# A change to a kernel

A Trainium2 kernel in Tile for eight cores. Each change is traced through the code before it is run; then its result is given, and at the end why.

## The inputs

From the reference program:

~~~python
D_MODEL = 1024
BATCH = 1
SEQ = 512
DEPTH = 2
CHUNK = 64
N_META = 16
SSM_GROUP = 16
SSM_GROUPS = D_MODEL // SSM_GROUP
SSM_STATE = 64
SSM_DT_MIN = 1e-3
SSM_DT_MAX = 1e-1
N_HEADS = 16
N_KV_HEADS = 4
HEAD_DIM = 64
Q_PER_KV = N_HEADS // N_KV_HEADS
WINDOW = 128
WINDOW_CHUNKS = WINDOW // CHUNK
QKV_DIM = (N_HEADS + 2 * N_KV_HEADS) * HEAD_DIM
D_FF = -(-8 * D_MODEL // (3 * 256)) * 256
RMS_EPS = 1e-5
NEG_INF = -1e30
kernel_name = "interleaved_s5_swa_sink_hybrid"
_drawn_inputs = setup_float32
def setup_float32(seed: int = 0) -> dict:
    key = jax.random.key(0)
    ks = jax.random.split(key, 24)
    n_ssm = (DEPTH + 1) // 2
    n_att = DEPTH // 2
    f32 = jnp.float32
    nrm = lambda k, shape, s: jax.random.normal(k, shape, f32) * s
    n_idx = jnp.arange(SSM_STATE, dtype=f32)
    return {
        "x": nrm(ks[0], (BATCH, SEQ, D_MODEL), 1.0),
        "meta_tokens": nrm(ks[1], (N_META, D_MODEL), 1.0),
        "ln_mix": 1.0 + nrm(ks[2], (DEPTH, D_MODEL), 0.02),
        "ln_ffn": 1.0 + nrm(ks[3], (DEPTH, D_MODEL), 0.02),
        "ssm_lam_re": -0.5 + nrm(ks[4], (n_ssm, SSM_GROUPS, SSM_STATE), 0.01),
        "ssm_lam_im": math.pi * n_idx[None, None, :] + nrm(ks[5], (n_ssm, SSM_GROUPS, SSM_STATE), 0.01),
        "ssm_log_dt": jax.random.uniform(ks[6], (n_ssm, SSM_GROUPS), f32,
                                         minval=math.log(SSM_DT_MIN), maxval=math.log(SSM_DT_MAX)),
        "ssm_b_re": nrm(ks[7], (n_ssm, SSM_GROUPS, SSM_STATE, SSM_GROUP), (2 * SSM_GROUP) ** -0.5),
        "ssm_b_im": nrm(ks[8], (n_ssm, SSM_GROUPS, SSM_STATE, SSM_GROUP), (2 * SSM_GROUP) ** -0.5),
        "ssm_c_re": nrm(ks[9], (n_ssm, SSM_GROUPS, SSM_GROUP, SSM_STATE), SSM_STATE ** -0.5),
        "ssm_c_im": nrm(ks[10], (n_ssm, SSM_GROUPS, SSM_GROUP, SSM_STATE), SSM_STATE ** -0.5),
        "ssm_d": nrm(ks[11], (n_ssm, D_MODEL), 1.0),
        "ssm_w_glu_a": nrm(ks[12], (n_ssm, D_MODEL, D_MODEL), D_MODEL ** -0.5),
        "ssm_w_glu_b": nrm(ks[13], (n_ssm, D_MODEL, D_MODEL), D_MODEL ** -0.5),
        "attn_w_qkv": nrm(ks[14], (n_att, D_MODEL, QKV_DIM), D_MODEL ** -0.5),
        "attn_b_qkv": nrm(ks[15], (n_att, QKV_DIM), 0.02),
        "attn_sinks": nrm(ks[16], (n_att, N_HEADS), 0.5),
        "attn_w_o": nrm(ks[17], (n_att, N_HEADS * HEAD_DIM, D_MODEL), (N_HEADS * HEAD_DIM) ** -0.5),
        "attn_b_o": nrm(ks[18], (n_att, D_MODEL), 0.02),
        "ffn_w_gate": nrm(ks[19], (DEPTH, D_MODEL, D_FF), D_MODEL ** -0.5),
        "ffn_w_up": nrm(ks[20], (DEPTH, D_MODEL, D_FF), D_MODEL ** -0.5),
        "ffn_w_down": nrm(ks[21], (DEPTH, D_FF, D_MODEL), D_FF ** -0.5),
        "ln_f": 1.0 + nrm(ks[22], (D_MODEL,), 0.02),
    }
def setup_float32(seed=0):
    import zlib
    import numpy as np
    out = dict(_drawn_inputs(seed))
    spreads = {}
    factors = {'ln_mix': 5.061,
     'ln_ffn': 2.93,
     'ssm_lam_re': 64.0,
     'attn_b_qkv': 2.863,
     'attn_sinks': 64.0,
     'attn_b_o': 19.821,
     'ln_f': 7.964}
    for name, (base, spread) in spreads.items():
        noise = np.random.default_rng([zlib.crc32(name.encode()), seed]).standard_normal(out[name].shape)
        drawn = base * np.exp(spread * noise) if base else spread * noise
        out[name] = __import__('jax').numpy.asarray(drawn.astype(out[name].dtype))
    for name, factor in factors.items():
        out[name] = (out[name] * factor).astype(out[name].dtype)
    return out
def setup_inputs():
    return {k: jnp.asarray(v).astype(jnp.bfloat16) for k, v in setup_float32(0).items()}
~~~

## The kernel

This version passes the check below. Parts that the changes do not touch are left out, as marked.

~~~python
import math
import concourse.bass as bass
from concourse import mybir
ALL = ("core_a", "core_b", "hbm")
G8 = [list(range(8))]
BF = mybir.dt.bfloat16
F32 = mybir.dt.float32
HF = mybir.dt.float16
AF = mybir.ActivationFunctionType
OP = mybir.AluOpType
AX = mybir.AxisListType
D = 1024
T = 8
NCH = 66
HALF = ((0, 34), (34, 32))
TOK = ((0, 272), (272, 256))
FT = ((0, 128), (128, 128), (256, 96))
EPS = 1e-5
MAGIC = 12582912.0
def input_shard_spec():
    return {
        "x": (None, None, ALL),
        "meta_tokens": (None, ALL),
        "ln_mix": (None, ALL),
        "ln_ffn": (None, ALL),
        "ssm_lam_re": (None, ALL, None),
        "ssm_lam_im": (None, ALL, None),
        "ssm_log_dt": (None, ALL),
        "ssm_b_re": (None, ALL, None, None),
        "ssm_b_im": (None, ALL, None, None),
        "ssm_c_re": (None, ALL, None, None),
        "ssm_c_im": (None, ALL, None, None),
        "ssm_d": (None, ALL),
        "ssm_w_glu_a": (None, None, ALL),
        "ssm_w_glu_b": (None, None, ALL),
        "attn_sinks": (None, ALL),
        "attn_w_o": (None, None, ALL),
        "attn_b_o": (None, ALL),
# ... lines 39 to 45 stand in the diff
    shape = list(ap.shape)
    shape[axis] = n
    return ap.to_broadcast(shape)
def kernel(tc, ins, outs):
    nc = tc.nc
    from contextlib import ExitStack
    with ExitStack() as st:
        sb = st.enter_context(tc.sbuf_pool(name="sb", bufs=1))
        wk = st.enter_context(tc.sbuf_pool(name="wk", bufs=2))
        ps = st.enter_context(tc.psum_pool(name="ps", bufs=8))
        build(tc, nc, ins, outs[0], sb, wk, ps)
def build(tc, nc, ins, out, sb, wk, psp):
    pe, ve, ac, po, sy = nc.tensor, nc.vector, nc.scalar, nc.gpsimd, nc.sync
    def S(shape, dt, name):
        return sb.tile(shape, dt, name=name)
    def W(shape, dt, tag, bufs=None):
        return wk.tile(shape, dt, name=tag, tag=tag, **({"bufs": bufs} if bufs else {}))
    def X(shape, dt, name, tag):
        return sb.tile(shape, dt, name=name, tag=tag)
    def P(shape, dt, name):
        return psp.tile(shape, dt, name=name, tag="ps")
    def tt(eng, o, a, b, op):
        return eng.tensor_tensor(out=o, in0=a, in1=b, op=op)
    def ts(eng, o, a, s1, s2, op0, op1=OP.bypass):
        return eng.tensor_scalar(out=o, in0=a, scalar1=s1, scalar2=s2, op0=op0, op1=op1)
    def stt(o, a, s, b, op0, op1):
        return ve.scalar_tensor_tensor(out=o, in0=a, scalar=s, in1=b, op0=op0, op1=op1)
    def act(o, i, f, **k):
        return ac.activation(out=o, in_=i, func=f, **k)
    def mm(o, l, r, start, stop):
        return pe.matmul(o, l, r, start=start, stop=stop)
    xs = S([NCH, T, 128], BF, "xs")
    lam = S([8, 2, 2, 64], BF, "lam")
    ldt = S([128, 8], BF, "ldt")
    braw = S([128, 2, 8, 16], BF, "braw")
    craw = S([128, 2, 2, 64], BF, "craw")
    rows = S([128, 2, 128], BF, "rows")
    cols = S([128, 8], BF, "cols")
    sy.dma_start(out=xs[2:NCH], in_=ins["x"][0].rearrange("(c t) d -> c t d", t=T))
    ac.dma_start(out=xs[0:2], in_=ins["meta_tokens"].rearrange("(c t) d -> c t d", t=T))
    for i, nm in enumerate(("ssm_lam_re", "ssm_lam_im")):
        eng = (sy, ac)[i]
        eng.dma_start(out=lam[:, i], in_=bc(ins[nm][0], 1, 2))
    po.dma_start(out=ldt[:], in_=ins["ssm_log_dt"][0].partition_broadcast(128))
    for i, nm in enumerate(("ssm_b_re", "ssm_b_im")):
        src = ins[nm][0].rearrange("g n p -> n g p")
        (sy, ac)[i].dma_start(out=braw[64 * i:64 * i + 64, 0], in_=src)
        (ac, sy)[i].dma_start(out=braw[64 - 64 * i:128 - 64 * i, 1], in_=src)
    for i, nm in enumerate(("ssm_c_re", "ssm_c_im")):
        src = ins[nm][0].rearrange("g p n -> (g p) n")
        po.dma_start(out=craw[:, 0, i], in_=src)
        po.dma_start(out=craw[:, 1, 1 - i], in_=src)
    po.dma_start(out=rows[:, 0], in_=ins["ln_mix"][0].partition_broadcast(128))
    po.dma_start(out=rows[:, 1], in_=ins["ssm_d"][0].partition_broadcast(128))
    wglu = S([128, 2, 8, 128], BF, "wglu")
# ... lines 101 to 110 stand in the diff
        sy.dma_start(out=wdn[l][:, 0:2], in_=ins["ffn_w_down"][l, 0:256].rearrange("(k p) f -> p k f", p=128))
        sy.dma_start(out=wdn[l][0:96, 2], in_=ins["ffn_w_down"][l, 256:352])
    for i, nm in enumerate(("ssm_w_glu_a", "ssm_w_glu_b")):
        sy.dma_start(out=wglu[:, i], in_=ins[nm][0].rearrange("(k p) f -> p k f", p=128))
    col = lambda ap: ap.unsqueeze(1)
    sy.dma_start(out=cols[:, 0:1], in_=col(ins["ln_ffn"][0]))
    sy.dma_start(out=cols[:, 1:2], in_=col(ins["ln_mix"][1]))
    sy.dma_start(out=cols[:, 2:3], in_=col(ins["ln_ffn"][1]))
    load_ffn(0)
    pid = sy.partition_id()
    wqkv = ins["attn_w_qkv"][0].rearrange("(k p) f -> p k f", p=128)
# ... lines 122 to 140 stand in the diff
                     fill=0.0, base=0, channel_multiplier=1)
    ident = wide[:, 0:128]
    id16 = S([128, 128], HF, "id16")
    po.tensor_copy(id16[:], ident)
    blk = S([128, 128], BF, "blk")
    po.memset(blk[:], 1.0 / D)
    po.affine_select(out=blk[:], in_=blk[:], pattern=[[-16, 8], [0, 16]], compare_op=OP.is_ge,
                     fill=0.0, base=0, channel_multiplier=1)
    po.affine_select(out=blk[:], in_=blk[:], pattern=[[16, 8], [0, 16]], compare_op=OP.is_ge,
                     fill=0.0, base=15, channel_multiplier=-1)
    NK = 82
    kt = S([128, NK], F32, "kt")
    po.iota(kt[:, 0:8], pattern=[[-1, 8]], base=7, channel_multiplier=0, allow_small_or_imprecise_dtypes=True)
    po.iota(kt[:, 8:16], pattern=[[1, 8]], base=1, channel_multiplier=0, allow_small_or_imprecise_dtypes=True)
    po.iota(kt[:, 16:82], pattern=[[8, 66]], base=-8, channel_multiplier=0, allow_small_or_imprecise_dtypes=True)
    onec = S([128, 1], BF, "onec")
    po.memset(onec[:], 1.0 / D)
    one8 = S([8, 128], BF, "one8")
    po.memset(one8[:], 1.0)
    sgn = S([128, 1], F32, "sgn")
    po.memset(sgn[0:64], -1.0)
    po.memset(sgn[64:128], 1.0)
    nsgn = S([128, 1], F32, "nsgn")
    po.memset(nsgn[0:64], 1.0)
    po.memset(nsgn[64:128], -1.0)
    halfpi = S([128, 1], F32, "halfpi")
    po.memset(halfpi[:], math.pi / 2)
    epst = S([128, 1], F32, "epst")
    po.memset(epst[:], EPS)
    colf = S([128, 8], F32, "colf")
    xT = P([128, 8, NCH], BF, "xT")
    xg = S([NCH, 8, T, 16], BF, "xg")
    xv = xs[:].rearrange("c t (g p) -> c g t p", g=8)
    ve.tensor_copy(xg[:, 0:5], xv[:, 0:5])
    ac.copy(xg[:, 5:8], xv[:, 5:8])
    for g in range(8):
        pe.transpose(xT[:, g], xg[:, g].rearrange("c t p -> c (t p)"), wide[0:NCH, 0:NCH])
    sq = S([128, 8, NCH], BF, "sq")
    act(sq[:], xT[:], AF.Square)
    pss = P([128, NCH], F32, "pss")
    for g in range(8):
        mm(pss[:], blk[:], sq[:, g], g == 0, g == 7)
    ss0 = S([128, NCH], F32, "ss0")
    ac.copy(ss0[:], pss[:])
    ss0g = S([128, 8, NCH], F32, "ss0g")
    with tc.collective(replica_groups=G8, shared_outs=[ss0g[:]], sems=1, stream="A") as cc:
        inc = cc.remote_dma_broadcast_einops(ss0g[:], ss0[:], remote_sem=cc.sems[0], repeat="R p f -> S p R f")
        cc.wait_inc(cc.sems[0], inc, acquire=[ss0g[:]])
    h0 = S([128, NCH, T], BF, "h0")
    hT = P([128, T, NCH], BF, "hT")
    for t in range(T):
        pe.transpose(hT[:, t], xs[:, t], wide[0:NCH, 0:NCH])
    ac.copy(h0[:], hT[:].rearrange("p t c -> p c t"))
    plam = P([128, 2, 8], BF, "plam")
    for i in range(2):
        pe.transpose(plam[:, i], lam[:, i], wide[0:8, 0:8])
    lre = S([128, 8], F32, "lre")
    ts(ve, lre[:], plam[:, 0], -1e-4, None, OP.min)
    lim = S([128, 8], F32, "lim")
    ve.tensor_copy(lim[:], plam[:, 1])
    dtt = S([128, 8], F32, "dtt")
    act(dtt[:], ldt[:], AF.Exp)
    f1 = S([128, 8], F32, "f1")
    stt(f1[:], lim[:], 1.0 / (2 * math.pi), dtt[:], OP.mult, OP.mult)
    a1 = S([128, 8], F32, "a1")
    tt(ve, a1[:], lre[:], dtt[:], OP.mult)
    ph = S([128, 8, NK], F32, "ph")
    tt(ve, ph[:], bc(f1[:], 2, NK), bc(kt[:], 1, 8), OP.mult)
    am = S([128, 8, 16], F32, "am")
    tt(ve, am[:], bc(a1[:], 2, 16), bc(kt[:, 0:16], 1, 8), OP.mult)
    mag = S([128, 8, 16], F32, "mag")
    act(mag[:], am[:], AF.Exp)
    rr = S([128, 8, NK], F32, "rr")
    ts(ve, rr[:], ph[:], MAGIC, -MAGIC, OP.add, OP.add)
    tt(ve, ph[:], ph[:], rr[:], OP.subtract)
    stt(rr[:], ph[:], -1.0, ph[:], OP.mult, OP.max)
    sn = S([128, 8, NK], F32, "sn")
    act(sn[:], ph[:], AF.Sin, scale=6.283185)
    cs = S([128, 8, NK], F32, "cs")
    act(cs[:], rr[:], AF.Sin, scale=-6.283185, bias=halfpi[:])
# ... lines 221 to 229 left out
    tt(po, den[:], den[:], t0[:], OP.add)
    ve.reciprocal(den[:], den[:])
# ... lines 232 to 236 left out
    ts(ve, nre[:], Lre[:, :, 8], -1.0, None, OP.add)
# ... lines 238 to 242 left out
    tt(ve, cre[:], cre[:], t1[:], OP.add)
    t2 = S([128, 8], F32, "t2")
    tt(ve, cim[:], nim, qre[:], OP.mult)
    tt(ve, t2[:], nre[:], qim[:], OP.mult)
    tt(ve, cim[:], cim[:], t2[:], OP.subtract)
    gain = rows[:, 0].rearrange("p (g c) -> p g c", g=8)
    BA = S([128, 8, 16], F32, "BA")
    BB = S([128, 8, 16], F32, "BB")
    tt(po, BA[:], braw[:, 0], gain, OP.mult)
    tt(po, BB[:], braw[:, 1], gain, OP.mult)
    ts(po, BB[:], BB[:], sgn[:], None, OP.mult)
    cA = S([128, 8, 16], F32, "cA")
    cB = S([128, 8, 16], F32, "cB")
    u1 = S([128, 8, 16], F32, "u1")
    u2 = S([128, 8, 16], F32, "u2")
    tt(ve, cA[:], BA[:], bc(cre[:], 2, 16), OP.mult)
    tt(ve, u1[:], BB[:], bc(cim[:], 2, 16), OP.mult)
    tt(ve, cA[:], cA[:], u1[:], OP.add)
    tt(ve, cB[:], BB[:], bc(cre[:], 2, 16), OP.mult)
    tt(ve, u2[:], BA[:], bc(cim[:], 2, 16), OP.mult)
    tt(ve, cB[:], cB[:], u2[:], OP.subtract)
    W1 = S([128, 8, T, 16], HF, "W1")
    W2 = S([128, 8, T, 16], HF, "W2")
    tt(ve, W1[:], bc(cA[:], 2, T), bc(Lre[:, :, 0:8], 3, 16), OP.mult)
    tt(ve, W2[:], bc(cB[:], 2, T), bc(Lim[:, :, 0:8], 3, 16), OP.mult)
    pc = P([128, 2, 128], BF, "pc")
    for i in range(2):
        pe.transpose(pc[:, i], craw[:, i], ident)
    CA = S([128, 8, 16], F32, "CA")
    CB = S([128, 8, 16], F32, "CB")
    C16 = S([128, 8, 16], HF, "C16")
    ts(ve, CA[:], pc[:, 0].rearrange("p (g c) -> p g c", g=8), nsgn[:], None, OP.mult)
    ts(ve, CB[:], pc[:, 1].rearrange("p (g c) -> p g c", g=8), -1.0, None, OP.mult)
    po.tensor_copy(C16[:], CA[:])
    Wst = S([128, 8, 128], HF, "Wst")
    Wsw = S([128, 8, 128], HF, "Wsw")
    for hf in range(2):
        pw = P([128, 4, 128], F32, "pw")
        for i in range(4):
            g = hf * 4 + i
            mm(pw[:, i], W1[:, g].rearrange("n t p -> n (t p)"), ident, True, False)
            mm(pw[:, i], W2[:, g].rearrange("n t p -> n (t p)"), ident, False, True)
        gs = slice(hf * 4, hf * 4 + 4)
        ac.copy(Wst[:, gs], pw[:])
        ac.copy(Wsw[:, gs, 0:64], pw[:, :, 64:128])
        ac.mul(out=Wsw[:, gs, 64:128], in_=pw[:, :, 0:64], mul=-1.0)
    pg = P([128, 8, 16], F32, "pgk")
    for g in range(8):
        mm(pg[:, g], W1[:, g].rearrange("n t p -> n (t p)"), C16[:, g], True, False)
        mm(pg[:, g], W2[:, g].rearrange("n t p -> n (t p)"), C16[:, g], False, True)
    K16 = S([128, 8, 16], HF, "K16")
    ac.copy(K16[:], pg[:])
    dg = S([128, 128], F32, "dg")
    tt(po, dg[:], rows[:, 0], rows[:, 1], OP.mult)
    dgr = W([128, 8, T, 16], F32, "vv", 2)
    tt(po, dgr[:], bc(dg[:].rearrange("p (g c) -> p g c", g=8), 2, T),
       bc(ident.rearrange("p (t c) -> p t c", t=T), 1, 8), OP.mult)
    M = S([128, 8, T, 16], HF, "M")
    for hf in range(2):
        pm = P([128, 4, 8, 16], F32, "pm")
        for i in range(4):
            t = hf * 4 + i
            mm(pm[:, i], wide[:, 16 * (7 - t):16 * (7 - t) + 128], K16[:], True, True)
        tsl = slice(hf * 4, hf * 4 + 4)
        tt(ve, M[:, :, tsl], pm[:].rearrange("p t g c -> p g t c"), dgr[:, :, tsl], OP.add)
    E1 = S([128, 8, T, 16], HF, "E1")
    E2 = S([128, 8, T, 16], HF, "E2")
    LreE, LimE = bc(Lre[:, :, 8:16], 3, 16), bc(Lim[:, :, 8:16], 3, 16)
    v1 = W([128, 8, T, 16], F32, "vv", 2)
    v2 = W([128, 8, T, 16], F32, "vv", 2)
    v3 = W([128, 8, T, 16], F32, "vv", 2)
    v4 = W([128, 8, T, 16], F32, "vv", 2)
    tt(ve, v1[:], bc(CA[:], 2, T), LreE, OP.mult)
    tt(po, v2[:], bc(CB[:], 2, T), LimE, OP.mult)
    tt(ve, E1[:], v1[:], v2[:], OP.add)
    tt(po, v3[:], bc(CB[:], 2, T), LreE, OP.mult)
    tt(ve, v4[:], bc(CA[:], 2, T), LimE, OP.mult)
    tt(ve, E2[:], v3[:], v4[:], OP.subtract)
    rate = S([128, 8, 35], F32, "rate")
    po.memset(rate[:], 0.0)
# ... lines 323 to 329 stand in the diff
    act(rs0[:], rs0[:], AF.Exp, scale=-0.5)
    u = S([128, 8, NCH], HF, "u")
    tt(ve, u[:], xT[:], bc(rs0[:], 1, 8), OP.mult)
    carry = None
    gsend = []
    for h in range(2):
        c0, n = HALF[h]
        wd = 35 if h == 0 else 32
        p1 = P([128, 8, wd - 1], F32, "p1")
        p2 = P([128, 8, wd - 1], F32, "p2")
        for g in range(8):
            rhs = u[:, g, c0:c0 + wd - 1]
            mm(p1[:, g], Wst[:, g], rhs, True, True)
            mm(p2[:, g], Wsw[:, g], rhs, True, True)
        cst = cs[:, :, 16 + c0:16 + c0 + wd]
        snt = sn[:, :, 16 + c0:16 + c0 + wd]
        b = S([128, 8, wd], F32, f"b{h}")
        b2 = W([128, 8, wd - 1], F32, "b2")
        s = S([128, 8, wd], F32, f"s{h}")
        tt(ve, b[:, :, 1:wd], p1[:], cst[:, :, 1:wd], OP.mult)
        tt(ve, b2[:], p2[:], snt[:, :, 1:wd], OP.mult)
        tt(ve, b[:, :, 1:wd], b[:, :, 1:wd], b2[:], OP.add)
        if h == 0:
            po.memset(b[:, :, 0:1], 0.0)
        else:
            ve.tensor_copy(b[:, :, 0:1], carry)
        r = rate if h == 0 else rateB
        ve.tensor_tensor_scan(out=s[:].rearrange("p g c -> p (g c)"), data0=r[:].rearrange("p g c -> p (g c)"),
                              data1=b[:].rearrange("p g c -> p (g c)"), initial=0.0, op0=OP.mult, op1=OP.add)
        carry = s[:, :, 34:35] if h == 0 else None
        q1 = S([128, 8, n], HF, f"q1{h}")
        q2 = S([128, 8, n], HF, f"q2{h}")
        tt(ve, q1[:], s[:, :, 0:n], cst[:, :, 0:n], OP.mult)
        tt(ve, q2[:], s[:, :, 0:n], snt[:, :, 0:n], OP.mult)
        gl = S([n, T, 8, 16], HF, f"gl{h}")
        for k in range(2):
            py = P([n, 4, T, 16], F32, "py")
            for i in range(4):
                g = k * 4 + i
                mm(py[:, i], u[:, g, c0:c0 + n], M[:, g], True, False)
                mm(py[:, i], q1[:, g], E1[:, g], False, False)
                mm(py[:, i], q2[:, g], E2[:, g], False, True)
            act(gl[:, :, k * 4:k * 4 + 4].rearrange("p t g c -> p g t c"), py[:], AF.Gelu_apprx_tanh)
        pt = P([128, T, n], HF, "pt")
        for t in range(T):
            pe.transpose(pt[:, t], gl[:, t], id16[0:n, 0:n])
        gs_ = S([128, n, T], HF, f"gs{h}")
# ... lines 377 to 645 stand in the diff
~~~

## The check

Each version is built for the chip and then run in the instruction-level simulator with its race detector on. The run must end, and the outputs must be finite and agree with the reference within bounds. A version can fail by a data race, a semaphore race, a deadlock, NaN or inf, wrong values, a read of memory that it has not written, or a refusal by the build. The simulator fills memory that was never written with NaN and refuses most reads of bytes that still belong to an earlier tile. Tile gives a tile its slot at its first write; tiles of one tag take their slots in the order in which the code first writes them, while other ready work may be reordered; a deadlock over slots is found when the kernel is built.

## Change 1, to the kernel above

~~~diff
--- before.py
+++ after.py
@@ -39,7 +39,6 @@
         "ffn_w_gate": (None, None, ALL),
         "ffn_w_up": (None, None, ALL),
         "ffn_w_down": (None, ALL, None),
-        "ln_f": (ALL,),
     }
 def bc(ap, axis, n):
     ap = ap.unsqueeze(axis)
@@ -101,10 +100,9 @@
     wgu = [S([128, 2, 8, 352], BF, f"wgu{l}") for l in range(2)]
     wdn = [S([128, 3, D], BF, f"wdn{l}") for l in range(2)]
     wq = S([128, 8, 128], BF, "wq")
-    wk2 = S([128, 8, 2, 64], BF, "wk2")
-    wv2 = S([128, 8, 2, 64], BF, "wv2")
+    wkv = S([128, 8, 2, 64], BF, "wkv")
     wo = S([128, 8, 128], BF, "wo")
-    lnf = S([128, 128], BF, "lnf")
+    lnf = S([32, D], BF, "lnf")
     def load_ffn(l):
         for i, nm in enumerate(("ffn_w_gate", "ffn_w_up")):
             sy.dma_start(out=wgu[l][:, i], in_=ins[nm][l].rearrange("(k p) f -> p k f", p=128))
@@ -122,19 +120,17 @@
     sy.dma_start(out=wq[:], in_=wqkv[:, :, bass.ds(pid * 128, 128)])
     kvo = (pid // 2) * 64
     for j in range(2):
-        sy.dma_start(out=wk2[:, :, j], in_=wqkv[:, :, bass.ds(kvo + 1024, 64)])
-        sy.dma_start(out=wv2[:, :, j], in_=wqkv[:, :, bass.ds(kvo + 1280, 64)])
+        sy.dma_start(out=wkv[:, :, j], in_=wqkv[:, :, bass.ds(kvo + 1024 + 256 * j, 64)])
     bqkv = ins["attn_b_qkv"][0].unsqueeze(1)
     sy.dma_start(out=cols[:, 3:4], in_=bqkv[bass.ds(pid * 128, 128)])
     for j in range(2):
         h = slice(64 * j, 64 * j + 64)
-        sy.dma_start(out=cols[h, 4:5], in_=bqkv[bass.ds(kvo + 1024, 64)])
-        sy.dma_start(out=cols[h, 5:6], in_=bqkv[bass.ds(kvo + 1280, 64)])
+        sy.dma_start(out=cols[h, 4:5], in_=bqkv[bass.ds(kvo + 1024 + 256 * j, 64)])
         sy.dma_start(out=cols[h, 7:8], in_=ins["attn_sinks"][0:1, j:j + 1].to_broadcast([64, 1]))
     sy.dma_start(out=cols[:, 6:7], in_=col(ins["attn_b_o"][0]))
     sy.dma_start(out=wo[:], in_=ins["attn_w_o"][0].rearrange("(k p) f -> p k f", p=128))
     load_ffn(1)
-    sy.dma_start(out=lnf[:], in_=ins["ln_f"][:].partition_broadcast(128))
+    sy.dma_start(out=lnf[:], in_=ins["ln_f"][:].partition_broadcast(32))
     wide = S([128, 240], BF, "wide")
     po.memset(wide[:], 1.0)
     po.affine_select(out=wide[:], in_=wide[:], pattern=[[-1, 240]], compare_op=OP.is_equal,
@@ -323,7 +319,8 @@
     po.tensor_copy(rate[:, :, 1:35], mag[:, :, 15:16].to_broadcast([128, 8, 34]))
     rateB = S([128, 8, 32], F32, "rateB")
     po.tensor_copy(rateB[:], rate[:, :, 0:32])
-    ve.tensor_copy(colf[:], cols[:])
+    ve.tensor_copy(colf[:, 0:5], cols[:, 0:5])
+    ve.tensor_copy(colf[:, 6:8], cols[:, 6:8])
     rs0 = S([128, NCH], F32, "rs0")
     ve.tensor_reduce(out=rs0[:], in_=ss0g[:].rearrange("p r c -> p c r"), axis=AX.X, op=OP.add)
     act(rs0[:], rs0[:], AF.Ln, bias=epst[:])
@@ -377,269 +374,327 @@
         ve.tensor_copy(gs_[:], pt[:].rearrange("p t c -> p c t"))
         gsend.append(gs_)
     streams = ("A", "B")
-    def allgather(h, pairs):
-        outs_ = [o for o, _, _ in pairs]
-        with tc.collective(replica_groups=G8, shared_outs=outs_, sems=len(pairs), stream=streams[h]) as cc:
-            for (o, i, pat), sem in zip(pairs, cc.sems):
-                inc = cc.remote_dma_broadcast_einops(o, i, remote_sem=sem, repeat=pat)
+    AGP = "R p f -> S p R f"
+    def exchange(m, triples, how="repeat"):
+        with tc.collective(replica_groups=G8, shared_outs=[o for o, _, _ in triples], sems=len(triples),
+                           stream=streams[m]) as cc:
+            for (o, i, pat), sem in zip(triples, cc.sems):
+                inc = cc.remote_dma_broadcast_einops(o, i, remote_sem=sem, **{how: pat})
                 cc.wait_inc(sem, inc, acquire=[o])
-    def alltoall(h, o, i):
-        with tc.collective(replica_groups=G8, shared_outs=[o], sems=1, stream=streams[h]) as cc:
-            inc = cc.remote_dma_broadcast_einops(o, i, remote_sem=cc.sems[0], rearrange="R p S f -> S p R f")
-            cc.wait_inc(cc.sems[0], inc, acquire=[o])
-    AGP = "R p f -> S p R f"
-    def send_normed(h, hres, n, lncol, key):
-        hs = S([128, n], HF, f"hs{key}{h}")
-        ts(ve, hs[:], hres, colf[:, lncol:lncol + 1], None, OP.mult)
-        s2 = S([128, n], BF, f"s2{key}{h}")
-        act(s2[:], hres, AF.Square)
+    NT = [n for _, n in TOK]
+    M0 = [n - 256 for n in NT]
+    g_, h1, h2, h3, hg, sg, R_, part, rcv, qb, pend = ([None, None] for _ in range(11))
+    kT = S([128, 528], HF, "kT")
+    vT = S([128, 528], HF, "vT")
+    vm = S([16, 64], HF, "vm")
+    sink = colf[:, 7:8]
+    for m in range(2):
+        qb[m] = S([128, 4, 128], HF, f"qb{m}")
+        po.memset(qb[m][:], 0.0)
+    selp = S([128, 48], HF, "selp")
+    po.memset(selp[:], 0.0)
+    self32 = S([128, 16], F32, "self32")
+    ve.tensor_reduce(out=self32[:], in_=ident.rearrange("k (r p) -> k p r", r=8), axis=AX.X, op=OP.add)
+    ve.tensor_copy(selp[:, 16:32], self32[:])
+    vpid = ve.partition_id()
+    def send_g(m):
+        g_[m] = X([128, 8, NT[m]], HF, f"gg{m}", f"X0{m}")
+        exchange(m, [(g_[m][:], gsend[m][:].rearrange("p c t -> p (c t)"), AGP)])
+    def glu_mm(m):
+        pa = P([128, NT[m]], F32, "pa")
+        pb = P([128, NT[m]], F32, "pb")
+        for k in range(8):
+            mm(pb[:], wglu[:, 1, k], g_[m][:, k], k == 0, k == 7)
+        for k in range(8):
+            mm(pa[:], wglu[:, 0, k], g_[m][:, k], k == 0, k == 7)
+        pend[m] = (pa, pb)
+    def glu_ep(m):
+        n = NT[m]
+        pa, pb = pend[m]
+        th = W([128, n], F32, "th")
+        tq = W([128, n], F32, "gt")
+        act(th[:], pb[:], AF.Exp, scale=-1.0)
+        ts(ve, th[:], th[:], 1.0, None, OP.add)
+        ve.reciprocal(th[:], th[:])
+        tt(ve, tq[:], pa[:], th[:], OP.mult)
+        h1[m] = S([128, n], F32, f"h1{m}")
+        tt(ve, h1[m][:], tq[:], h0[:, HALF[m][0]:HALF[m][0] + HALF[m][1]].rearrange("p c t -> p (c t)"), OP.add)
+    def send_h(m, res, lncol, key):
+        n = res[m].shape[1]
+        hs = S([128, n], HF, f"hs{key}{m}")
+        ts(ve, hs[:], res[m][:], colf[:, lncol:lncol + 1], None, OP.mult)
+        s2 = S([128, n], BF, f"s2{key}{m}")
+        act(s2[:], res[m][:], AF.Square)
         pr = P([1, n], F32, "pr")
         mm(pr[:], onec[:], s2[:], True, True)
-        ss = S([1, n], BF, f"ss{key}{h}")
+        ss = S([1, n], BF, f"ss{key}{m}")
         ac.copy(ss[:], pr[:])
-        hg = X([128, 8, n], HF, f"hg{key}{h}", f"X1{h}")
-        sg = S([8, n], BF, f"sg{key}{h}")
-        allgather(h, [(hg[:], hs[:], AGP), (sg[:], ss[:], "R p f -> S (R p) f")])
-        return hg, sg
-    def rstd(sg, n, key):
+        hg[m] = X([128, 8, n], HF, f"hg{key}{m}", f"X{dict(a=1, b=3, c=1)[key]}{m}")
+        sg[m] = S([8, n], BF, f"sg{key}{m}")
+        exchange(m, [(hg[m][:], hs[:], AGP), (sg[m][:], ss[:], "R p f -> S (R p) f")])
+    def rstd(m, n):
         pr = P([128, n], F32, "prs")
-        mm(pr[:], one8[:], sg[:], True, True)
+        mm(pr[:], one8[:], sg[m][:], True, True)
         R = W([128, n], F32, "R", 4)
         act(R[:], pr[:], AF.Ln, bias=epst[:])
         act(R[:], R[:], AF.Exp, scale=-0.5)
-        return R
-    def ffn_up(h, l, hg, R, n):
-        a = S([128, 3, n], HF, f"act{l}{h}")
+        R_[m] = R
+    def up(m, l, mids=()):
+        n = hg[m].shape[2]
+        a = X([128, 3, n], HF, f"act{l}{m}", f"act{m}")
         for f, (f0, fn) in enumerate(FT):
             pg_ = P([fn, n], F32, "pgate")
             pu_ = P([fn, n], F32, "pup")
             for k in range(8):
-                mm(pg_[:], wgu[l][:, 0, k, f0:f0 + fn], hg[:, k], k == 0, k == 7)
+                mm(pg_[:], wgu[l][:, 0, k, f0:f0 + fn], hg[m][:, k], k == 0, k == 7)
+            if f == 0:
+                rstd(m, n)
+            gt = W([fn, n], F32, "gt")
+            th = W([fn, n], F32, "th")
+            tt(ve, gt[:], pg_[:], R_[m][0:fn], OP.mult)
+            act(th[:], gt[:], AF.Exp, scale=-1.0)
             for k in range(8):
-                mm(pu_[:], wgu[l][:, 1, k, f0:f0 + fn], hg[:, k], k == 0, k == 7)
-            gt = W([fn, n], F32, "gt")
-            ut = W([fn, n], F32, "ut")
-            th = W([fn, n], F32, "th")
-            t_ = W([fn, n], F32, "tq")
-            tt(ve, gt[:], pg_[:], R[0:fn], OP.mult)
-            act(th[:], gt[:], AF.Exp, scale=-1.0)
-            tt(ve, ut[:], pu_[:], R[0:fn], OP.mult)
+                mm(pu_[:], wgu[l][:, 1, k, f0:f0 + fn], hg[m][:, k], k == 0, k == 7)
             ts(ve, th[:], th[:], 1.0, None, OP.add)
             ve.reciprocal(th[:], th[:])
-            tt(ve, t_[:], gt[:], th[:], OP.mult)
-            tt(ve, a[0:fn, f], t_[:], ut[:], OP.mult)
-        return a
-    h1 = []
-    g1 = []
-    for h in range(2):
-        t0_, n = TOK[h]
-        c0, nch = HALF[h]
-        gg = X([128, 8, n], HF, f"gg{h}", f"X0{h}")
-        allgather(h, [(gg[:], gsend[h][:].rearrange("p c t -> p (c t)"), AGP)])
-        pa = P([128, n], F32, "pa")
-        pb = P([128, n], F32, "pb")
-        for k in range(8):
-            mm(pb[:], wglu[:, 1, k], gg[:, k], k == 0, k == 7)
-        for k in range(8):
-            mm(pa[:], wglu[:, 0, k], gg[:, k], k == 0, k == 7)
-        th = W([128, n], F32, "th")
-        act(th[:], pb[:], AF.Exp, scale=-1.0)
-        tq = W([128, n], F32, "gt")
-        ts(ve, th[:], th[:], 1.0, None, OP.add)
-        ve.reciprocal(th[:], th[:])
-        tt(ve, tq[:], pa[:], th[:], OP.mult)
-        hh = S([128, n], F32, f"h1{h}")
-        tt(ve, hh[:], tq[:], h0[:, c0:c0 + nch].rearrange("p c t -> p (c t)"), OP.add)
-        h1.append(hh)
-        g1.append(send_normed(h, hh[:], n, 0, "a"))
-    h2 = []
-    g2 = []
-    for h in range(2):
-        _, n = TOK[h]
-        hg, sg = g1[h]
-        R = rstd(sg, n, f"Ra{h}")
-        a = ffn_up(h, 0, hg, R, n)
-        part = X([128, 8, n], HF, f"part{h}", f"X2{h}")
+            tt(ve, gt[:], gt[:], th[:], OP.mult)
+            tt(ve, a[0:fn, f], gt[:], pu_[:], OP.mult)
+            for i, fun in mids:
+                if i == f:
+                    fun()
+        pend[m] = a
+    def down0(m, mids=()):
+        n = NT[m]
+        a = pend[m]
+        part[m] = X([128, 8, n], HF, f"part{m}", f"X2{m}")
         for r in range(8):
             pd = P([128, n], F32, "pd")
             for f, (f0, fn) in enumerate(FT):
                 mm(pd[:], wdn[0][0:fn, f, r * 128:r * 128 + 128], a[0:fn, f], f == 0, f == 2)
             if r % 2:
-                ac.copy(part[:, r], pd[:])
+                ve.tensor_copy(part[m][:, r], pd[:])
             else:
-                ve.tensor_copy(part[:, r], pd[:])
-        rcv = X([128, 8, n], HF, f"rcv{h}", f"X0{h}")
-        alltoall(h, rcv[:], part[:])
-        r4 = W([128, 4, n], F32, "r4")
-        r2 = W([128, 2, n], F32, "r2")
-        tt(ve, r4[:], rcv[:, 0:4], rcv[:, 4:8], OP.add)
+                ac.copy(part[m][:, r], pd[:])
+            for i, fun in mids:
+                if i == r:
+                    fun()
+        rcv[m] = X([128, 8, n], HF, f"rcv{m}", f"X4{m}")
+        exchange(m, [(rcv[m][:], part[m][:], "R p S f -> S p R f")], "rearrange")
+    def reduce0(m):
+        n = NT[m]
+        r4 = W([128, 4, n], HF, "vv", 2)
+        r2 = W([128, 2, n], F32, "vv", 2)
+        tt(ve, r4[:], rcv[m][:, 0:4], rcv[m][:, 4:8], OP.add)
         tt(ve, r2[:], r4[:, 0:2], r4[:, 2:4], OP.add)
-        hh = S([128, n], F32, f"h2{h}")
         tt(ve, r2[:, 0], r2[:, 0], r2[:, 1], OP.add)
-        tt(ve, hh[:], r2[:, 0], h1[h][:], OP.add)
-        h2.append(hh)
-        g2.append(send_normed(h, hh[:], n, 1, "b"))
-    kT = S([128, 528], HF, "kT")
-    vT = S([128, 528], HF, "vT")
-    vm = S([16, 128], HF, "vm")
-    h3 = []
-    g3 = []
-    h3b = []
-    qb = []
-    for h in range(2):
-        q = S([128, 4, 128], HF, f"qb{h}")
-        po.memset(q[:], 0.0)
-        qb.append(q)
-    sink = colf[:, 7:8]
-    for h in range(2):
-        t0_, n = TOK[h]
-        m0 = n - 256
-        hg, sg = g2[h]
-        R = rstd(sg, n, f"Rb{h}")
+        tt(ve, r2[:, 0], r2[:, 0], R_[m][:], OP.mult)
+        h2[m] = S([128, n], F32, f"h2{m}")
+        tt(ve, h2[m][:], r2[:, 0], h1[m][:], OP.add)
+    def qkv(m):
+        t0_, n = TOK[m]
+        m0 = M0[m]
         pk = P([128, n], F32, "pk")
         for k in range(8):
-            mm(pk[:], wk2[:, k].rearrange("p a b -> p (a b)"), hg[:, k], k == 0, k == 7)
+            mm(pk[:], wkv[:, k].rearrange("p a b -> p (a b)"), hg[m][:, k], k == 0, k == 7)
+        rstd(m, n)
+        kv = W([128, n], F32, "gt")
+        tt(ve, kv[:], pk[:], R_[m][:], OP.mult)
+        sl = slice(t0_, t0_ + n)
+        ts(ve, vT[64:128, sl], kv[64:128], colf[64:128, 4:5], None, OP.add)
+        act(kT[0:64, sl], kv[0:64], AF.Identity, bias=colf[0:64, 4:5])
+        act(kT[64:128, sl], kv[0:64], AF.Identity, bias=colf[0:64, 4:5])
         pq = P([128, 256], F32, "pq")
         for k in range(8):
-            mm(pq[:], wq[:, k], hg[:, k, m0:n], k == 0, k == 7)
-        pv = P([128, n], F32, "pv")
-        for k in range(8):
-            mm(pv[:], wv2[:, k].rearrange("p a b -> p (a b)"), hg[:, k], k == 0, k == 7)
-        kq = W([128, n], F32, "gt")
-        tt(ve, kq[:], pk[:], R[:], OP.mult)
-        act(kT[:, t0_:t0_ + n], kq[:], AF.Identity, bias=colf[:, 4:5])
+            mm(pq[:], wq[:, k], hg[m][:, k, m0:n], k == 0, k == 7)
         qq = W([128, 256], F32, "gt")
-        tt(ve, qq[:], pq[:], R[:, m0:n], OP.mult)
+        tt(ve, qq[:], pq[:], R_[m][:, m0:n], OP.mult)
         for j in range(2):
             hs_ = slice(64 * j, 64 * j + 64)
-            act(qb[h][hs_, :, hs_], qq[hs_].rearrange("p (c q) -> p c q", c=4), AF.Identity, bias=colf[hs_, 3:4])
-        vq = W([128, n], F32, "gt")
-        tt(ve, vq[:], pv[:], R[:], OP.mult)
-        ts(ve, vT[:, t0_:t0_ + n], vq[:], colf[:, 5:6], None, OP.add)
-        vw = S([128, 4, 128], HF, f"vw{h}")
-        pvw = P([128, 4, 128], HF, "pvw")
+            o_, i_ = qb[m][hs_, :, hs_], qq[hs_].rearrange("p (c q) -> p c q", c=4)
+            if j:
+                act(o_, i_, AF.Identity, bias=colf[hs_, 3:4])
+            else:
+                ts(ve, o_, i_, colf[hs_, 3:4], None, OP.add)
+    def attn(m, mids=()):
+        mids = dict(mids)
+        vw = S([128, 4, 64], HF, f"vw{m}")
+        pvw = P([128, 5, 64], HF, "pvw")
+        idv = id16[64:128, 64:128]
         for i in range(4):
-            c = 4 * h + i
+            c = 4 * m + i
             if c == 0:
-                pe.transpose(pvw[0:64, 0], vT[:, 16:80], id16[:])
+                pe.transpose(pvw[0:64, 0], vT[64:128, 16:80], idv)
             else:
-                pe.transpose(pvw[:, i], vT[:, 16 + 64 * (c - 1):16 + 64 * (c + 1)], id16[:])
-        if h == 0:
-            ve.tensor_copy(vw[0:64, 0], pvw[0:64, 0])
-            ve.tensor_copy(vw[:, 1:4], pvw[:, 1:4])
-            pvm = P([16, 128], HF, "pvm")
-            pe.transpose(pvm[:], vT[:, 0:16], id16[:])
-            ve.tensor_copy(vm[:], pvm[:])
-        else:
-            ve.tensor_copy(vw[:], pvw[:])
-        po_ = P([128, 4, 128], F32, "pout")
+                pe.transpose(pvw[:, i], vT[64:128, 16 + 64 * (c - 1):16 + 64 * (c + 1)], idv)
+        if m == 0:
+            pe.transpose(pvw[0:16, 4], vT[64:128, 0:16], idv)
+        sc = []
         for pr_ in range(2):
-            sc = P([128, 2, 144], F32, "sc")
+            s_ = P([128, 2, 144], F32, "sc")
+            for i in range(2):
+                c = 4 * m + 2 * pr_ + i
+                lq = qb[m][:, 2 * pr_ + i]
+                if c < 2:
+                    w_ = 80 if c == 0 else 144
+                    mm(s_[:, i, 0:w_], lq, kT[:, 0:w_], True, True)
+                else:
+                    mm(s_[:, i, 0:16], lq, kT[:, 0:16], True, True)
+                    mm(s_[:, i, 16:144], lq, kT[:, 16 + 64 * (c - 1):16 + 64 * (c + 1)], True, True)
+            sc.append(s_)
+        if 0 in mids:
+            mids[0]()
+        nk = [[80 if 4 * m + 2 * p + i == 0 else 144 for i in range(2)] for p in range(2)]
+        prb, lsum = [], []
+        for pr_ in range(2):
+            s_ = sc[pr_]
             mx = W([128, 2], F32, "mx")
-            for i in range(2):
-                c = 4 * h + 2 * pr_ + i
-                lo = 16 if c == 0 else 16 + 64 * (c - 1)
-                nk = 64 if c == 0 else 128
-                lq = qb[h][:, 2 * pr_ + i]
-                mm(sc[:, i, 0:16], lq, kT[:, 0:16], True, True)
-                mm(sc[:, i, 16:16 + nk], lq, kT[:, lo:lo + nk], True, True)
-            if h == 0 and pr_ == 0:
-                ve.tensor_reduce(out=mx[:, 0:1], in_=sc[:, 0, 0:80], axis=AX.X, op=OP.max)
-                ve.tensor_reduce(out=mx[:, 1:2], in_=sc[:, 1], axis=AX.X, op=OP.max)
+            if nk[pr_][0] < 144:
+                ve.tensor_reduce(out=mx[:, 0:1], in_=s_[:, 0, 0:80], axis=AX.X, op=OP.max)
+                ve.tensor_reduce(out=mx[:, 1:2], in_=s_[:, 1], axis=AX.X, op=OP.max)
             else:
-                ve.tensor_reduce(out=mx[:], in_=sc[:], axis=AX.X, op=OP.max)
+                ve.tensor_reduce(out=mx[:], in_=s_[:], axis=AX.X, op=OP.max)
             nm = W([128, 2], F32, "nm")
             ts(ve, mx[:], mx[:], 0.125, sink, OP.mult, OP.max)
             ts(ve, nm[:], mx[:], -1.0, None, OP.mult)
-            prb = W([128, 2, 144], HF, "prb")
+            p_ = W([128, 2, 144], HF, "prb")
             l_ = W([128, 2], F32, "lsum")
             es = W([128, 2], F32, "es")
-            ptw = P([128, 2, 128], HF, "ptw")
-            ptm = P([16, 2, 128], HF, "ptm")
             for i in range(2):
-                c = 4 * h + 2 * pr_ + i
-                nk = 80 if c == 0 else 144
-                act(prb[:, i, 0:nk], sc[:, i, 0:nk], AF.Exp, scale=0.125, bias=nm[:, i:i + 1], accum_out=l_[:, i:i + 1])
+                w_ = nk[pr_][i]
+                act(p_[:, i, 0:w_], s_[:, i, 0:w_], AF.Exp, scale=0.125, bias=nm[:, i:i + 1], accum_out=l_[:, i:i + 1])
             act(es[:], nm[:], AF.Exp, bias=sink)
+            prb.append(p_)
+            lsum.append((l_, es))
+        if m == 0:
+            ve.tensor_copy(vw[0:64, 0], pvw[0:64, 0])
+            ve.tensor_copy(vw[:, 1:4], pvw[:, 1:4])
+            ve.tensor_copy(vm[:], pvw[0:16, 4])
+        else:
+            ve.tensor_copy(vw[:], pvw[:, 0:4])
+        if 1 in mids:
+            mids[1]()
+        pts = []
+        for pr_ in range(2):
+            l_, es = lsum[pr_]
+            p_ = prb[pr_]
             tt(ve, l_[:], l_[:], es[:], OP.add)
             ve.reciprocal(l_[:], l_[:])
+            ptw = P([128, 4, 128], HF, "ptw")
+            for i in range(2):
+                w_ = nk[pr_][i]
+                ts(ve, p_[:, i, 0:w_], p_[:, i, 0:w_], l_[:, i:i + 1], None, OP.mult)
+                pe.transpose(ptw[0:w_ - 16, i], p_[:, i, 16:w_], id16[:])
+                pe.transpose(ptw[0:16, 2 + i], p_[:, i, 0:16], id16[:])
+            pts.append(ptw)
+        po_ = P([64, 4, 128], F32, "pout")
+        for pr_ in range(2):
+            ptw = pts[pr_]
             pT = W([128, 2, 128], HF, "pT")
             pTm = W([16, 2, 128], HF, "pTm")
+            if nk[pr_][0] < 144:
+                ac.copy(pT[0:64, 0], ptw[0:64, 0])
+                ac.copy(pT[:, 1], ptw[:, 1])
+            else:
+                ac.copy(pT[:], ptw[:, 0:2])
+            ve.tensor_copy(pTm[:], ptw[0:16, 2:4])
             for i in range(2):
-                c = 4 * h + 2 * pr_ + i
-                nk = 64 if c == 0 else 128
-                ts(ve, prb[:, i, 0:16 + nk], prb[:, i, 0:16 + nk], l_[:, i:i + 1], None, OP.mult)
-                pe.transpose(ptw[0:nk, i], prb[:, i, 16:16 + nk], id16[:])
-                pe.transpose(ptm[:, i], prb[:, i, 0:16], id16[:])
-            if h == 0 and pr_ == 0:
-                ve.tensor_copy(pT[0:64, 0], ptw[0:64, 0])
-                ve.tensor_copy(pT[:, 1], ptw[:, 1])
-            else:
-                ve.tensor_copy(pT[:], ptw[:])
-            ac.copy(pTm[:], ptm[:])
-            for i in range(2):
-                c = 4 * h + 2 * pr_ + i
-                nk = 64 if c == 0 else 128
+                w_ = nk[pr_][i] - 16
                 o_ = po_[:, 2 * pr_ + i]
-                mm(o_, vw[0:nk, 2 * pr_ + i], pT[0:nk, i], True, False)
+                mm(o_, vw[0:w_, 2 * pr_ + i], pT[0:w_, i], True, False)
                 mm(o_, vm[:], pTm[:, i], False, True)
-        oT = S([128, 4, 64], HF, f"oT{h}")
-        ve.tensor_copy(oT[0:64], po_[0:64, :, 0:64])
-        ac.copy(oT[64:128], po_[64:128, :, 64:128])
-        og = X([128, 8, 256], HF, f"og{h}", f"X0{h}")
-        allgather(h, [(og[:], oT[:].rearrange("p c q -> p (c q)"), AGP)])
+        oT = S([128, 4, 64], HF, f"oT{m}")
+        ve.tensor_copy(oT[0:64], po_[:, :, 0:64])
+        ac.copy(oT[64:128], po_[:, :, 64:128])
+        og = X([128, 8, 256], HF, f"og{m}", f"X0{m}")
+        g_[m] = og
+        exchange(m, [(og[:], oT[:].rearrange("p c q -> p (c q)"), AGP)])
+    def wo_(m):
         pw_ = P([128, 256], F32, "pwo")
         for k in range(8):
-            mm(pw_[:], wo[:, k], og[:, k], k == 0, k == 7)
-        hh = S([128, 256], F32, f"h3{h}")
-        stt(hh[:], pw_[:], colf[:, 6:7], h2[h][:, m0:n], OP.add, OP.add)
-        h3.append(hh)
-        g3.append(send_normed(h, hh[:], 256, 2, "c"))
-        hb = S([128, 256], HF, f"h3b{h}")
-        hl = S([128, 256], HF, f"h3l{h}")
-        ac.copy(hb[:], hh[:])
-        tt(ve, hl[:], hh[:], hb[:], OP.subtract)
-        h3b.append((hb, hl))
-    for h in range(2):
-        hg, sg = g3[h]
-        R = rstd(sg, 256, f"Rc{h}")
-        a = ffn_up(h, 1, hg, R, 256)
-        part = X([128, 8, 2, 128], HF, f"fpart{h}", f"X2{h}")
+            mm(pw_[:], wo[:, k], g_[m][:, k], k == 0, k == 7)
+        h3[m] = S([128, 256], F32, f"h3{m}")
+        stt(h3[m][:], pw_[:], colf[:, 6:7], h2[m][:, M0[m]:NT[m]], OP.add, OP.add)
+    rtok, resT = [None, None], [None, None]
+    def resid(m):
+        hb = S([128, 256], HF, f"h3b{m}")
+        ac.copy(hb[:], h3[m][:])
+        pt = P([128, 2, 128], HF, "prt")
+        for tl in range(2):
+            pe.transpose(pt[:, tl], hb[:, tl * 128:tl * 128 + 128], id16[:])
+        resT[m] = S([128, 2, 128], HF, f"resT{m}")
+        ve.tensor_copy(resT[m][:], pt[:])
+        pr = P([128, 2], F32, "prk")
+        for tl in range(2):
+            mm(pr[:, tl:tl + 1], sg[m][:, tl * 128:tl * 128 + 128], one8[:, 0:1], True, True)
+        rt = S([128, 2], F32, f"rtok{m}")
+        act(rt[:], pr[:], AF.Ln, bias=epst[:])
+        act(rt[:], rt[:], AF.Exp, scale=-0.5)
+        rtok[m] = rt
+    def down1(m, mids=()):
+        a = pend[m]
+        rt = rtok[m]
+        part[m] = X([128, 2, 8, 128], HF, f"fpart{m}", f"X2{m}")
         for tl in range(2):
             for ch in range(2):
                 pd = P([128, 4, 128], F32, "pdn")
                 for f, (f0, fn) in enumerate(FT):
                     mm(pd[:], a[0:fn, f, tl * 128:tl * 128 + 128], wdn[1][0:fn, f, ch * 512:ch * 512 + 512], f == 0, f == 2)
-                o_ = part[:, ch * 4:ch * 4 + 4, tl]
+                o_ = part[m][:, tl, ch * 4:ch * 4 + 4]
                 if ch:
-                    ac.copy(o_, pd[:])
+                    ts(ve, o_, pd[:], rt[:, tl:tl + 1], None, OP.mult)
                 else:
-                    ve.tensor_copy(o_, pd[:])
-        rcv = X([128, 8, 2, 128], HF, f"frcv{h}", f"X0{h}")
-        alltoall(h, rcv[:].rearrange("p r a b -> p r (a b)"), part[:].rearrange("p r a b -> p r (a b)"))
-        p4 = P([128, 2, 128], F32, "p4")
-        for r in range(8):
-            mm(p4[:], ident, rcv[:, r], r == 0, False)
+                    act(o_, pd[:], AF.Copy, scale=rt[:, tl:tl + 1])
+            mine = part[m][:, tl, bass.ds(vpid, 1)].rearrange("p a b -> p (a b)")
+            tt(ve, mine, mine, resT[m][:, tl], OP.add)
+        rcv[m] = X([128, 2, 1024], HF, f"frcv{m}", f"X4{m}")
+        exchange(m, [(rcv[m][:].rearrange("p a b -> p (a b)"), part[m][:].rearrange("p a r b -> p (a r b)"),
+                      "R (S p) f -> S (R p) f")], "rearrange")
+    def final(m):
+        pf = [P([32, 512], F32, "pf") for _ in range(2)]
+        fs = S([32, 4], F32, f"fs{m}")
+        ob = S([32, 2, 512], BF, f"ob{m}")
+        for ch in range(2):
+            for tl in range(2):
+                mm(pf[ch][:], selp[:, 16 - 16 * tl:48 - 16 * tl], rcv[m][:, tl, ch * 512:ch * 512 + 512], tl == 0, tl == 1)
+            junk = W([32, 512], BF, "junk")
+            act(junk[:], pf[ch][:], AF.Square, accum_out=fs[:, ch:ch + 1])
+        tt(ve, fs[:, 2:3], fs[:, 0:1], fs[:, 1:2], OP.add)
+        act(fs[:, 3:4], fs[:, 2:3], AF.Ln, scale=1.0 / D, bias=epst[0:32])
+        act(fs[:, 3:4], fs[:, 3:4], AF.Exp, scale=-0.5)
+        for ch in range(2):
+            stt(ob[:, ch], pf[ch][:], fs[:, 3:4], lnf[:, ch * 512:ch * 512 + 512], OP.mult, OP.mult)
+        fo = X([128, 2, 1024], BF, f"fo{m}", f"X0{m}")
+        exchange(m, [(fo[:, tl], ob[16 * tl:16 * tl + 16].rearrange("p a b -> p (a b)"), "R p f -> S (R p) f")
+                     for tl in range(2)])
         for tl in range(2):
-            for j in range(2):
-                mm(p4[:, tl], h3b[h][j][:, tl * 128:tl * 128 + 128], ident, False, tl == 1 and j == 1)
-        h4 = S([128, 2, 128], F32, f"h4{h}")
-        ve.tensor_copy(h4[:], p4[:])
-        fs = S([128, 2], F32, f"fs{h}")
-        junk = S([128, 2, 128], BF, f"junk{h}")
-        for tl in range(2):
-            act(junk[:, tl], p4[:, tl], AF.Square, accum_out=fs[:, tl:tl + 1])
-        fg = S([128, 8, 2], F32, f"fg{h}")
-        allgather(h, [(fg[:], fs[:], AGP)])
-        fr = S([128, 2], F32, f"fr{h}")
-        ve.tensor_reduce(out=fr[:], in_=fg[:].rearrange("p r t -> p t r"), axis=AX.X, op=OP.add)
-        act(fr[:], fr[:], AF.Ln, scale=1.0 / D, bias=epst[:])
-        act(fr[:], fr[:], AF.Exp, scale=-0.5)
-        ob = S([128, 2, 128], BF, f"ob{h}")
-        for tl in range(2):
-            stt(ob[:, tl], h4[:, tl], fr[:, tl:tl + 1], lnf[:], OP.mult, OP.mult)
-        fo = X([128, 8, 2, 128], BF, f"fo{h}", f"X1{h}")
-        allgather(h, [(fo[:].rearrange("p r a b -> p r (a b)"), ob[:].rearrange("p a b -> p (a b)"), AGP)])
-        for tl in range(2):
-            t0_ = 256 * h + 128 * tl
-            sy.dma_start(out=out[0, t0_:t0_ + 128].rearrange("t (r f) -> t r f", r=8), in_=fo[:, :, tl])
+            t0_ = 256 * m + 128 * tl
+            eng = (sy, ac)[tl]
+            eng.dma_start(out=out[0, t0_:t0_ + 128], in_=fo[:, tl])
+    ET = mybir.EngineType
+    with tc.manual_schedule(engines={ET.PE, ET.Activation, ET.DVE}):
+        for m in range(2):
+            send_g(m)
+        glu_mm(0)
+        glu_ep(0)
+        glu_mm(1)
+        send_h(0, h1, 0, "a")
+        glu_ep(1)
+        send_h(1, h1, 0, "a")
+        up(0, 0)
+        down0(0)
+        up(1, 0, [(2, lambda: (reduce0(0), send_h(0, h2, 1, "b")))])
+        down0(1)
+        qkv(0)
+        attn(0, [(1, lambda: (reduce0(1), send_h(1, h2, 1, "b")))])
+        qkv(1)
+        wo_(0)
+        send_h(0, h3, 2, "c")
+        attn(1)
+        up(0, 1, [(1, lambda: (wo_(1), send_h(1, h3, 2, "c")))])
+        resid(0)
+        down1(0)
+        up(1, 1)
+        resid(1)
+        down1(1)
+        final(0)
+        final(1)
~~~

### Trace

1. Hunks in order.
 - `ln_f` leaves the shard spec, and `lnf` becomes `[32, D]`.
 - `wkv` replaces `wk2`/`wv2`, and column 4 of `cols` now holds K bias over V bias.
 - `colf` is copied without column 5.
 - The tail becomes functions under `tc.manual_schedule` for PE, Activation and DVE. It adds tags X3, X4 and `act{m}`, and puts r4/r2 on `vv`. The up-branch RMS factor moves behind the down projection.
 - Attention keeps V at 64 columns. Layer 1's down result goes through a token-wise all-to-all with the residual folded in, then `selp` sums it and `fo` gathers it.

2. `ln_f`: `attn_b_qkv` and `attn_w_qkv` are sliced by `pid` with full offsets, so replicated inputs have no spec entry, as far as the printed tail of the spec shows. `ln_f` is then 1024 long, and `partition_broadcast(32)` fills `[32, 1024]`. Both readers, `lnf[:, 0:512]` and `lnf[:, 512:1024]`, are covered.

3. `wkv`: j=0 loads 64 columns at kvo+1024 (K), j=1 at kvo+1280 (V). `pk` then has K in partitions 0-63 and V in 64-127. `cols[0:64, 4]` is K bias, `cols[64:128, 4]` V bias. `vT[64:128]` uses `colf[64:128, 4:5]`. Both kT halves read `kv[0:64]` with bias `colf[0:64, 4:5]`, so input and bias agree, and only the output starts at 64, a quadrant start. Is `vT[0:64]` read unwritten? Every transpose reads `vT[64:128]`: no.

4. `colf` column 5: readers use columns 0, 1, 2, 3, 4, 6 and 7. Each is loaded into `cols` and copied.

5. V transposes: input `[64, 128]` at partition 64, identity `id16[64:128, 64:128]`, output `[128, 64]`. Row starts match. `pvw` is 5*64*2 = 640 bytes, within a bank. For m=0 the copies read `[0:64, 0]`, `[:, 1:4]` and `[0:16, 4]`, all written. For m=1 all four entries are full.

6. Scores: c=0 writes 80 columns, c=1 writes kT[0:144], c=3 ends at 16+256 = 272, c=7 at 528. `kT` is written for 0-271 by `qkv(0)` and 272-527 by `qkv(1)`, before each `attn`. `s_` is 1152 bytes. Max and Exp use 80 for chunk 0.

7. Output: `vw[0:w_]` is `[w,64]`, `pT` is `[w,128]`, `po_` is `[64,4,128]`. Each start/stop pair closes before the next start, so the bank-wide clear described in the Trainium skill's PSUM page harms no open sum. `oT[64:128]` takes head 1's columns. `ptw` is read by ACT (entries 0-1) and DVE (entries 2-3) in one bank and quadrant. Can they collide? The tile is one tensor, and the same-bank tracking orders two engines' accesses; manual scheduling fixes order, not the dependencies.

8. RMS algebra: `a = silu(gR) * u` lacks R on the up factor. Down is linear per token, and `reduce0` multiplies `R_[m]`. At `reduce0(0)`, inside `up(1, 0)` at f=2, `R_[0]` is still key a; `rstd(1)` changed only `R_[1]`. At `reduce0(1)`, inside `attn(0)`, `qkv(0)` has replaced only `R_[0]`. The order of R tiles is a0, a1, b0, b1, c0, c1 over four buffers: c0 needs a0 free, last read in `reduce0(0)`. For layer 1, `rtok` comes from `sg[m]` of key c: lhsT `[8,128]` by `[8,1]` gives the same mean per token. `onec` already divides by D.

9. fp16 range: unnormalised `hs` is h times a gain near 3, or near 5 for key b, and layer-0 partials are larger by the residual's rms. Values of tens to hundreds stay far below 65504. The dropped low half of h3 costs one fp16 rounding, finer than the bf16 output.

10. Final exchange: source core R sends partitions S*16..S*16+15, and core S stores them at R*16+p, all 2048 elements ordered (tl, r, b). `fpart[:, tl, ch*4:ch*4+4]` holds features ch*512 on. `mine` is block `vpid`, this core's features, and `resT` is [token, feature]. Each residual is added exactly once, after ACT and DVE wrote the two halves, by tracked dependencies.

11. `selp`: `self32[k, p]` is 1 where k mod 16 = p. For tl=0, columns 16:48 put the sum in rows 0-15 and zeros in 16-31. For tl=1, columns 0:32 put it in rows 16-31. Both products cover `[32, 512]`, one 2 KiB bank, accumulated. `fo` gathers `ob[16*tl...]` to R*16+p, which is token 128*tl+R*16+p. The output DMA writes 256m+128tl on.

12. Operands: `stt(ob...)` has one PSUM input, and the SBUF operands start at partition 0. `a = gt * pu_` and `tq = pa * th` have one PSUM input each. `AF.Copy` with a pointer scale: the Trainium skill's ScalarE page describes scale as an immediate or a per-partition pointer. Whether the builder objects for Copy is not shown.

13. Slots under fixed order. PSUM: `attn(0)` opens pvw, sc, sc, pr, ptw, ptw, pout: seven of eight; pk, prs and pq have readers earlier in each queue. `up` with a mid holds at most pg_, pu_ and one or two more. `final` holds two. `glu_mm(1)` opens two after `glu_ep(0)` consumed two. Per-pair W tags (`prb`, `lsum`, `es`, `nm`) have two live and two buffers. No queue reaches a write whose release lies later.

14. X tags: X0 goes gg (`glu_mm`), og (`wo_`), fo. X1 goes hga, then hgc after `up(m, 0)`. X2 goes part, then fpart. X4 goes rcv, then frcv after `reduce0`. `act{m}` layer 0 is last read in `down0(m)`, before `up(m, 1)`. Each previous reader comes first in program order. Could cores wait crosswise? All run the same order, and every exchange is traced before its consumer.

15. Space: X3 and X4 add 4*4352 = 17408 bytes, `lnf` 1792, `ob` 3072. Removed are r4/r2 (13056), ut/tq (4352), shared act (about 3200), wv2 (2048), h4 (2048) and h3l (1024). Net growth is negative.

16. Weighing: no fault was followed to a failure. The riskiest new access is `part[m][:, tl, bass.ds(vpid, 1)]` feeding the new `(S p)` all-to-all. Program-order tracking on `part` and the index run in steps 10 and 11 close it. Residual doubt lies in builder acceptance of the pointer-scaled Copy and the new exchange pattern. The forecast is a pass.

Verdict before the run: it passes the check (chance of passing: 77 in 100).

### Result

The version passed the check.

## Why change 1 passed

A near version read memory that it had not written, or went out of bounds:

~~~text
concourse.bass_interp.WorkerFailure: Worker process crashed during simulation: 1 (exit code 1), 2 (exit code 1), 3 (exit code 1), 4 (exit code 1), 5 (exit code 1), 6 (exit code 1), 7 (exit code 1), 8 (exit code 1)
Worker 1 raised RuntimeError: Attempt to read data for sbuf tensor cols_109 (id: 12) accessed memory that's partially uninitialized
(The other workers' errors are in this exception's `raised`, and on stderr.)
~~~

From that version to this one:

~~~diff
--- before.py
+++ after.py
@@ -320,5 +320,6 @@
     rateB = S([128, 8, 32], F32, "rateB")
     po.tensor_copy(rateB[:], rate[:, :, 0:32])
-    ve.tensor_copy(colf[:], cols[:])
+    ve.tensor_copy(colf[:, 0:5], cols[:, 0:5])
+    ve.tensor_copy(colf[:, 6:8], cols[:, 6:8])
     rs0 = S([128, NCH], F32, "rs0")
     ve.tensor_reduce(out=rs0[:], in_=ss0g[:].rearrange("p r c -> p c r"), axis=AX.X, op=OP.add)
~~~

The change stops writing column 5 of `cols`: the loop that held `cols[h, 5:6]` now loads, of the biases, only `cols[h, 4:5]`, with K bias for j=0 and V bias for j=1. The full-width copy `ve.tensor_copy(colf[:], cols[:])` would still read all eight columns, one of them never written. The near version kept that copy, and its message names the tensor: `cols_109` "accessed memory that's partially uninitialized". The message does not name the instruction; the differing lines make this copy the reader.

This version copies `colf[:, 0:5]` and `colf[:, 6:8]`. Columns 0 to 4, 6 and 7 of `cols` are each loaded over 128 partitions, columns 4 and 7 in two halves of 64. The later readers take `colf` columns 0, 1, 2 (`send_h`), 3 and 4 (`qkv`), 6 (`wo_`) and 7 (`sink`), so nothing reads column 5 of either tile. In the parent kernel the same full copy was sound because `cols[h, 5:6]` was loaded for both halves.

The deciding rule is the check's own: never-written memory holds NaN and its read by a copy is refused. The code shows which column that is, and the message confirms the tile.

On a chip. No chip run of this version is shown, and a pass in the simulator leaves that open.

The trace in hindsight. The outcome was right. Step 4 closed the spot where the near version broke, though briefly: it never said that column 5 of `cols` had lost its writer.

Step 15 miscounts, though its conclusion "Net growth is negative" holds. With `wk` at two buffers, the old r4 took 4*272*4*2 = 8704 bytes and r2 4352, so 13056 is right, but X3 and X4 add 2*(4352+4096) = 16896, not "4*4352 = 17408". Sharing `act{m}` saves 3072 bytes, not about 3200. The step also leaves out the new `resT` tiles (1024) and the growth of `junk` (1024), which do not turn the sign.

Step 16 called the indexed `part[m]` access riskiest; the near run points to the `colf` copy.

Step 2 rested on an inference, that an input without a spec entry is replicated; the spec itself is printed in full between the kernel and the diff, and it has no entry for `attn_w_qkv` or `attn_b_qkv`. The result settles the doubts about `AF.Copy` with a pointer scale and the `(S p)` exchange for build and simulator.

To carry over. When a change drops the load of one column of a packed tile, list every reader of the whole tile, full-width copies included, and check that each column read still has a writer.
